# A change to a kernel

A Trainium2 kernel in raw Bass. Each change is traced through the code before it is run; then its result is given, and at the end why.

## The inputs

From the reference program:

~~~python
D_MODEL = 1024
BATCH = 1
SEQ = 512
DEPTH = 1
CHUNK = 64
N_META = 16
Q_BLOCK = 128
EPS = 1e-6
GLA_HEADS = 4
GLA_DK = 64
GLA_DV = 128
GLA_GATE_RANK = 16
GLA_TAU = 16.0
GLA_QK = GLA_HEADS * GLA_DK
GLA_VW = GLA_HEADS * GLA_DV
MLA_HEADS = 4
MLA_Q_RANK = 256
MLA_KV_RANK = 128
MLA_NOPE = 128
MLA_ROPE = 64
MLA_V = 128
MLA_OUT = MLA_HEADS * MLA_V
ROPE_BASE = 10000.0
D_MIX = GLA_VW + MLA_OUT
IN_WIDTHS = (GLA_QK, GLA_QK, GLA_VW, GLA_VW, GLA_GATE_RANK, MLA_Q_RANK, MLA_KV_RANK, MLA_ROPE)
D_IN = sum(IN_WIDTHS)
N_GROUPS = 8
EXPERTS_PER_GROUP = 8
N_EXPERTS = N_GROUPS * EXPERTS_PER_GROUP
TOP_K = 2
D_EXPERT = 512
MOE_BLOCK = 128
HG_HEADS = 8
HG_DK = 64
HG_DV = 64
HG_WIDTH = HG_HEADS * HG_DK
CONV_WIDTH = 512
CONV_K = 3
N_BRANCH = 2
PEER_HEADS = 8
PEER_NKEYS = 128
PEER_N = PEER_NKEYS * PEER_NKEYS
PEER_QDIM = 256
PEER_HALF = PEER_QDIM // 2
PEER_TOPK = 16
PEER_BLOCK = 128
IN_SPLITS = [HG_WIDTH] * 4 + [CONV_WIDTH] * 3 + [N_BRANCH * D_MODEL]
def setup_inputs(seed=0):
    out = dict(first_inputs(seed))
    for name, value in second_inputs(seed + 1).items():
        if name != "x":
            out[name + "_2"] = value
    return out
def setup_inputs(seed=0):
    import zlib
    import numpy as np
    out = dict(_drawn_inputs(seed))
    spreads = {}
    factors = {'mla_q_norm': 4.65,
     'mla_kv_norm': 3.791,
     'router_group_b': 11.61,
     'router_expert_b': 12.656,
     'hg_lb_logits_2': 4.142,
     'hg_out_norm_g_2': 12.171,
     'norm_final_g_2': 23.859,
     'gla_b_a': 3.236,
     'gla_out_norm': 6.238,
     'ffn_norm': 3.574,
     'norm_ffn_g_2': 10.805}
    for name, (base, spread) in spreads.items():
        noise = np.random.default_rng([zlib.crc32(name.encode()), seed]).standard_normal(out[name].shape)
        drawn = base * np.exp(spread * noise) if base else spread * noise
        out[name] = __import__('jax').numpy.asarray(drawn.astype(out[name].dtype))
    for name, factor in factors.items():
        out[name] = (out[name] * factor).astype(out[name].dtype)
    return out
~~~

## The kernel

This version passes the check below. Parts that the changes do not touch are left out, as marked.

~~~python
import math
from contextlib import ExitStack
import numpy as np
import concourse.bass as bass
from concourse import mybir
F32 = mybir.dt.float32
U32 = mybir.dt.uint32
I32 = mybir.dt.int32
ACT = mybir.ActivationFunctionType
ALU = mybir.AluOpType
AX = mybir.AxisListType
P = 128
D = 1024
KD = D // P
# ... lines 15 to 17 left out
NT = SEQ // P
# ... lines 19 to 21 left out
HT = SEQ // 2
FIRST, SECOND = slice(META, META + HT), slice(META + HT, L)
# ... lines 24 to 37 left out
KH = HG_W // P
PEER_H, NKEYS, TOPK = 8, 128, 16
RING = 10
# ... lines 41 to 44 left out
    at = 0
# ... lines 46 to 54 left out
        self.engine, self.sem, self.n = engine, sem, 0
# ... lines 56 to 59 left out
class Core:
    def __init__(self, nc, stack):
        self.nc, self.stack = nc, stack
        self.psum = stack.enter_context(nc.psum_tensor("psum", [P, 8, 512], F32))
        self.sems = []
    def sem(self, name):
        self.sems.append(self.nc.alloc_semaphore(name=name))
        return self.sems[-1]
    def lasting(self, name):
        return self.nc.alloc_semaphore(name="lasting_" + name)
# ... lines 70 to 73 left out
    def sb(self, name, shape, dt=F32):
        return self.stack.enter_context(self.nc.sbuf_tensor("sb_" + name, shape, dt))
# ... lines 76 to 79 left out
        self.core, self.name = core, name
# ... lines 81 to 85 left out
    def sb(self, name, shape, dt=F32):
        return self.stack.enter_context(self.core.nc.sbuf_tensor(f"{self.name}_{name}", shape, dt))
    def sem(self, name):
        return self.core.sem(f"{self.name}_{name}")
# ... lines 90 to 93 left out
        self.rows = core.sb("rows", [P, KD, 512])
# ... lines 95 to 108 left out
    core.h = core.sb("h", [P, KD, L])
    core.y = core.sb("y", [P, KD, SEQ])
    core.ones = core.sb("ones", [P, P])
    core.ident = core.sb("ident", [P, P])
    core.vec = core.sb("vec", [P, VEC_W])
    core.m3 = core.sb("m3", [P, SEQ])
FIRST_TILES = (11, 0, 1, 2, 3, 10, 8, 9, 4, 5, 6, 7)
FIRST_JOBS = ("T11", "T0", "T1", "T2", "T3", "V4", "V0", "V1", "V2", "V3", "MU", "T10", "T8", "T9", "T4", "T5",
# ... lines 117 to 121 left out
def first_mixer(core, A, y):
    nc, ps, vec, ident = core.nc, core.psum, core.vec, core.ident
    PAIRS, NC, HALF = 2, SEQ // CHUNK, L // 2
# ... lines 125 to 161 left out
        p_ps, mx, ex, pn, t_ps, t_out, pv_ps, pv_out = (
            st.sem(n) for n in ("psc", "mx", "ex", "pn", "tp", "to", "pvp", "pvo"))
        w_tile, w_ready, w_used, turns = core.w.tiles, core.w.ready, core.w.summed, core.w.turns
        core.w.turns += len(FIRST_TILES) // U
        at = {name: n for n, name in enumerate(FIRST_JOBS)}
# ... lines 167 to 576 left out
                        dve.scalar_tensor_tensor(out=xn[:, k, c], in0=h[:, k, c], scalar=vec[:, VEC["mix"]][:, k:k + 1],
                                                 in1=n_rs[:, c], op0=ALU.mult, op1=ALU.mult).then_inc(xn_ready, 1)
# ... lines 579 to 683 left out
                def normalize(n):
                    dve.wait_ge(ex, n + 1)
                    step(dve.reciprocal(stat[:, 3, n:n + 1], stat[:, 2, n:n + 1]))
                    c = keys_of(n)
                    dve.tensor_scalar(prob[:, n % 3, 0:c], prob[:, n % 3, 0:c], stat[:, 3, n:n + 1], None, ALU.mult).then_inc(pn, 1)
# ... lines 689 to 694 left out
def route(core, A, y, wr, landed, gathered, T_rows, gates, block_tok, spill):
    nc, ps, ident, h = core.nc, core.psum, core.ident, core.h
    NS = SPILL + 1
# ... lines 698 to 704 left out
        rows = core.w.rows[:].rearrange("p (i b) c -> p i (b c)", b=2)
# ... lines 706 to 717 left out
        ex = st.sb("ex", [P, NS + 1])
# ... lines 719 to 724 left out
        pick, both = room(0, [2, NT, N_EXPERTS]), room(512, [NT, N_EXPERTS])
# ... lines 726 to 954 left out
def experts(core, A, wr, landed, gathered, got, work, T_rows, Y_rows, block_tok, spill):
    nc, ps, ident = core.nc, core.psum, core.ident
    F, RING, PAIRS = D_EXPERT, MOE_RING, N_EXPERTS // 2
# ... lines 958 to 970 left out
        used = [st.sem(n) for n in ("gate", "up", "down")]
# ... lines 972 to 1015 left out
        def result_out(act, u, n, wait):
            act.wait_ge(used[DOWN], n + 1)
            act.wait_ge(stored[u], wait)
            for b in range(2):
                act.activation(yo[:, u, b * 512:(b + 1) * 512], ps[:, 6 + b], ACT.Copy).then_inc(yo_ready, 1)
# ... lines 1021 to 1143 left out
    nc, ps, ident, vec, h, xn = core.nc, core.psum, core.ident, core.vec, core.h, core.y
# ... lines 1145 to 1153 left out
        (weighed, mixed, t_ps, added, squared, gains_ready, summed, plain, inv4, root4) = (
            st.sem(n) for n in ("weighed", "mixed", "tps", "added", "sq", "gains", "sum", "plain", "inv4", "root4"))
# ... lines 1156 to 1205 left out
                def add(i):
                    dve.wait_ge(t_ps, i + 1)
                    dve.tensor_tensor(tile(h, i), tile(h, i), ps[:, 2 * i:2 * i + 2].rearrange("p b (k c) -> p (b k) c", c=P),
                                      ALU.add).then_inc(added, 1)
# ... lines 1210 to 1262 left out
    conv = [A["w_in2b"][part * KH + p] for p in range(KH) for part in (1, 2, 0)]
# ... lines 1264 to 1271 left out
def second_mixer(core, A, ya1, halo):
    nc, ps, vec, ident = core.nc, core.psum, core.vec, core.ident
    NC, NL = SEQ // CHUNK, len(LEVELS) + 1
    with core.stage("mix2") as st:
# ... lines 1276 to 1286 left out
        ga = st.sb("ga", [P, KD, SEQ])
        eb, kd = ga[:, 0:KH], ga[:, KH:KD]
        F = st.sb("F", [P, 2, KH, SEQ])
        Q, K = st.sb("Q", [P, 2, KH, SEQ]), st.sb("K", [P, 2, KH, SEQ])
# ... lines 1291 to 1309 left out
        FQG, GA, CONV, GB, BR, OUT = 0, 12, 20, 32, 40, 48
# ... lines 1311 to 1314 left out
        with nc.Block() as block:
# ... lines 1316 to 1330 left out
            def _(pe):
                def product(n):
                    pe.wait_ge(w_ready[n % U], 16 * (turns + n // U + 1))
                    turn = bank_turn(n)
# ... lines 1335 to 1355 left out
                def updates():
                    pe.wait_ge(kt_out, NT)
                    pe.wait_ge(copied, 2 * KH + NT)
                    for j in range(NC - 1):
                        i, r = j // 2, slice(CHUNK * (j % 2), CHUNK * (j % 2) + CHUNK)
                        for hd in range(HG_H):
                            c = slice(HG_D * hd, HG_D * hd + HG_D)
                            o = slice(HG_D * (hd % 2), HG_D * (hd % 2) + HG_D)
                            at = (j // 2 % 2) * 256 + (hd // 2) * HG_D
                            last = nc.tensor.matmul(ps[o, 2 * (j % 2) + j // 4, at:at + HG_D], kdt[r, i, c], v[r, i, c], start=True, stop=True)
                    last.then_inc(u_ps, 1)
                def level(n, tiles=range(NT)):
# ... lines 1368 to 1372 left out
                    for i in tiles:
# ... lines 1374 to 1377 left out
                        for hd in range(HG_H):
                            r = slice(64 * (hd % 2), 64 * (hd % 2) + 64)
                            kk = K[r, n % 2, hd // 2, c] if n < NL - 1 else k[r, hd // 2, c]
# ... lines 1381 to 1384 left out
                def outputs():
                    pe.wait_ge(s_out, 2 * NL * NT)
                    for p in range(KH):
                        for i in range(NT):
                            for half in range(2):
# ... lines 1390 to 1393 left out
                                for j in (2 * i, 2 * i + 1):
                                    last = nc.tensor.matmul(ps[r, p, j * CHUNK:(j + 1) * CHUNK], state[r, p, j],
                                                            qe[r, p, j * CHUNK:(j + 1) * CHUNK], start=False, stop=j % 2 == 1,
                                                            skip_group_check=True)
                        last.then_inc(o_ps, 1)
                def sums(p):
# ... lines 1400 to 1584 left out
            def _(dve):
# ... lines 1586 to 1646 left out
                for j in range(NC - 1):
                    at = (j // 2 % 2) * 256
# ... lines 1649 to 1689 left out
                for m in range(KD):
# ... lines 1691 to 1693 left out
                    dve.tensor_scalar(xn[:, m, 0:HT], core.h[:, m, FIRST], vec[:, VEC["ffn2"]][:, m:m + 1], None, ALU.mult).then_inc(raw, 1)
# ... lines 1695 to 1697 left out
                dve.sem_inc(next_inv, 1)
# ... lines 1699 to 1701 left out
QUERIES = 2 * PEER_H
# ... lines 1703 to 1722 stand in the diff
    if name == "query":
        return A["w_query"][m % QUERIES]
# ... lines 1725 to 1729 left out
def peer(core, A, late, halo, out):
    nc, ps, ident, h = core.nc, core.psum, core.ident, core.h
    hn = core.y
# ... lines 1733 to 1741 stand in the diff
        q = st.sb("q", [P, 2, HT])
        near = st.sb("near", [P, H, 2, 2 * NKEYS])
# ... lines 1744 to 1748 left out
        square = st.sb("square", [P, 2, K * K])
        cand, cand2, hit = square[:, 0], square[:, 1], square[:].rearrange("p s (a b) -> p s a b", b=K)
# ... lines 1751 to 1762 stand in the diff
        hr = core.w.rows[:].rearrange("p (i b) c -> p i (b c)", b=2)
# ... lines 1764 to 1794 stand in the diff
                def result_out(i):
                    sp.wait_ge(done, i + 1)
# ... lines 1797 to 1812 stand in the diff
                    sp.dma_start(out[NT - 1][:, 512 * c:512 * (c + 1)], res[:, 512 * c:512 * (c + 1)]).then_inc(saved, 16)
                sp.wait_ge(saved, 16 * NT + 16)
            @block.gpsimd
            def _(pool):
                for n in range(NT * PICKS):
                    g, slot = n // K, n % RING
                    i, j = tile_of(g), head_of(g) * K + n % K
# ... lines 1820 to 1826 stand in the diff
            @block.tensor
            def _(pe):
# ... lines 1829 to 1832 left out
                def query(m):
# ... lines 1834 to 1837 left out
                    if m == QUERIES:
                        pe.wait_ge(hn_ready, 1)
                    for k in range(KD):
# ... lines 1841 to 1873 stand in the diff
                                         start=k % 4 == 0, stop=False, skip_group_check=True)
# ... lines 1875 to 1914 left out
                def late_sum():
                    pe.wait_ge(added, KD)
                    pe.wait_ge(late_sq, KD)
# ... lines 1918 to 1945 stand in the diff
                            late_sum()
                        elif name == "conv":
# ... lines 1948 to 1950 left out
                        elif m < OUT:
                            branches(m - BR)
# ... lines 1953 to 1971 stand in the diff
                    n = place_of["query", 2 * r + 1]
# ... lines 1973 to 1975 left out
                    act.activation(q[:].rearrange("p s c -> p (s c)"), ps[:, 4], ACT.Copy).then_inc(q_out, 1)
# ... lines 1977 to 1983 stand in the diff
                    act.wait_ge(w_used[n % U], turns + n // U + 1)
                    if x >= 3:
                        act.wait_ge(conv_done, x // 3)
                    act.activation(conv_c, ps[:, 6, 0:HT], ACT.Copy).then_inc(conv_copied, 1)
                def gate_out(m):
                    n = place_of["late", m]
                    act.wait_ge(w_used[n % U], turns + n // U + 1)
                    act.activation(ga[:, m] if m < KD else gb[:, m - KD], ps[:, 6 + m % 2, 0:HT], ACT.Copy).then_inc(gated, 1)
                def sigmoids(n):
                    act.wait_ge(gated, KD * (n + 1))
                    t, ready = ((ga, sig_a), (gb[:], sig_b))[n]
                    act.activation(t, t, ACT.Sigmoid).then_inc(ready, 1)
# ... lines 1996 to 2022 stand in the diff
                    if i >= 1:
                        act.wait_ge(saved, 16 * i)
                    act.activation(res.rearrange("p (b c) -> p b c", b=2),
                                   ps[:, BANK[i]:BANK[i] + 2], ACT.Square, accum_out=stat[:, i, 0:1]).then_inc(squared, 1)
                    act.wait_ge(meaned, i + 1)
                    act.activation(stat[:, i, 3:4], stat[:, i, 2:3], ACT.Sqrt).then_inc(rooted, 1)
                def last_gelu(x):
# ... lines 2030 to 2042 stand in the diff
                    act.wait_ge(saved, 16 * i)
                    for c in range(2):
                        act.wait_ge(half_sum, c + 1)
                        act.activation(res[:, 512 * c:512 * (c + 1)], ps[:, BANK[i] + c], ACT.Square,
                                       accum_out=tail[:, c:c + 1]).then_inc(half_squared, 1)
# ... lines 2048 to 2090 stand in the diff
                last_squares()
            @block.vector
            def _(dve):
                step = Chain(dve, own)
                dve.tensor_tensor(hn[:, :, 0:HT], hn[:, :, 0:HT], first_rs.unsqueeze(1).to_broadcast([P, KD, HT]), ALU.mult).then_inc(scaled, 1)
# ... lines 2096 to 2107 left out
                def experts_found(g):
# ... lines 2109 to 2113 left out
                    dve.sem_inc(e_in, 1)
                def picks_found(g):
                    i, h = tile_of(g), head_of(g)
                    step(dve.tensor_copy(idf[:], idx[:]))
                    step(dve.tensor_scalar(part[:, 0], pos[:], 4, None, ALU.logical_shift_right))
# ... lines 2119 to 2156 stand in the diff
                    dve.wait_ge(half_squared, 1)
# ... lines 2158 to 2162 left out
                    dve.sem_inc(meaned, 1)
                    dve.wait_ge(rooted, i + 1)
                    for c in range(2):
                        dve.scalar_tensor_tensor(out=res[:, 512 * c:512 * (c + 1)], in0=ps[:, BANK[i] + c],
                                                 scalar=stat[:, i, 3:4], in1=gain[:, 512 * c:512 * (c + 1)],
                                                 op0=ALU.mult, op1=ALU.mult).then_inc(done, 1)
# ... lines 2169 to 2177 stand in the diff
                    step(dve.tensor_scalar(stat[:, i, 1:2], stat[:, i, 0:1], 1.0 / D, EPS, ALU.mult, ALU.add))
                    step(dve.reciprocal(stat[:, i, 2:3], stat[:, i, 1:2]))
                    dve.sem_inc(meaned, 1)
                    dve.wait_ge(rooted, i + 1)
                    for c in range(2):
                        last = dve.scalar_tensor_tensor(out=res[:, 512 * c:512 * (c + 1)], in0=ps[:, BANK[i] + c],
                                                        scalar=stat[:, i, 3:4], in1=gain[:, 512 * c:512 * (c + 1)],
                                                        op0=ALU.mult, op1=ALU.mult)
                    step(last)
                    dve.sem_inc(done, 1)
                def convolved(p):
                    n, w = place_of["conv", 3 * p + 2], core.vec[:, VEC["conv"]]
                    dve.wait_ge(conv_copied, p + 1)
                    dve.wait_ge(w_used[n % U], turns + n // U + 1)
                    dve.tensor_copy(cc[:, 0:2], halo[:, p])
                    step(dve.tensor_tensor(cc[:, 2:], conv_c, ps[:, 7, 0:HT], ALU.mult))
                    step(dve.tensor_scalar(yb1[:, p], cc[:, 2:], w[:, 2 * KH + p:2 * KH + p + 1], None, ALU.mult))
                    for back in (1, 2):
                        tap = (2 - back) * KH + p
                        step(dve.scalar_tensor_tensor(out=yb1[:, p], in0=cc[:, 2 - back:2 - back + HT], scalar=w[:, tap:tap + 1], in1=yb1[:, p],
                                                      op0=ALU.mult, op1=ALU.add))
                    dve.tensor_tensor(yb1[:, p], yb1[:, p], ps[:, 7, HT:], ALU.mult).then_inc(conv_done, 1)
                def merge(m):
                    n = place_of["late", BR + m]
                    if m == 0:
                        dve.wait_ge(sig_a, 1)
                        dve.wait_ge(sig_b, 1)
                    dve.wait_ge(w_used[n % U], turns + n // U + 1)
                    dve.tensor_tensor(ga[:, m], ga[:, m], ps[:, 6 + m % 2, 0:HT], ALU.mult)
                    step(dve.tensor_tensor(gb[:, m], gb[:, m], ps[:, 6 + m % 2, HT:], ALU.mult))
                    dve.tensor_tensor(ga[:, m], ga[:, m], gb[:, m], ALU.add).then_inc(merged, 1)
                def add(m):
                    n = place_of["late", OUT + m]
                    dve.wait_ge(w_used[n % U], turns + n // U + 1)
                    dve.tensor_tensor(h[:, m, SECOND], h[:, m, SECOND], ps[:, 6 + m % 2, 0:HT], ALU.add).then_inc(added, 1)
                def normalize():
                    dve.wait_ge(late_ss, 1)
                    step(dve.tensor_scalar(mean, ps[:, 6, 0:HT], 1.0 / D, EPS, ALU.mult, ALU.add))
                    step(dve.reciprocal(mean, mean))
                    dve.sem_inc(late_inv, 1)
                def normalized():
# ... lines 2219 to 2223 left out
                    dve.sem_inc(hn_ready, 1)
                for g in range(2):
# ... lines 2226 to 2254 stand in the diff
        core = Core(nc, stack)
        core.w = Weights(core)
# ... lines 2257 to 2259 left out
        with core.stage("second") as st:
            late = st.sb("late", [P, 2, KH, HT])
# ... lines 2262 to 2272 left out
def constants():
# ... lines 2274 to 2293 left out
    c["reset_main"] = np.broadcast_to(starts[MAIN], (P, SEQ))
# ... lines 2295 to 2300 stand in the diff
    order = np.zeros(P, np.float32)
    for slot in range(P):
# ... lines 2303 to 2365 left out
~~~

## The check

Each version is built for the chip and then run in the instruction-level simulator with its race detector on. The run must end, and the outputs must be finite and agree with the reference within bounds. A version can fail by a data race, a semaphore race, a deadlock, NaN or inf, wrong values, a read of memory that it has not written, or a refusal by the build. The simulator fills memory that was never written with NaN and refuses most reads of bytes that still belong to an earlier tile. The race detector takes semaphore waits and drains, with what follows from them, as order. Queue order serves between TensorE's matmuls and transposes, except in the row-tile case below; on another engine it does not order a compute instruction's write after an earlier compute instruction's read, whatever the distance. It also counts as data races, when nothing orders them, two engines on one PSUM bank and 32-partition quadrant, reads included; two matmuls from different row tiles of one tiling mode into one bank and quadrant; and two Pool instructions in which different Q7 cores both read or both write the same 16 partitions, the cores being counted from each operand's start partition. A wait on an engine's compute instruction covers its earlier compute instructions. Most reads of SBUF or PSUM bytes last written under another tensor's name are refused, padding included.

## Change 1, to the kernel above

~~~diff
--- before.py
+++ after.py
@@ -1703,20 +1703,24 @@
 GA, GB, BR, OUT = (KD * n for n in range(4))
 LATE = 4 * KD
 JOBS_AT = {}
+FAN, PART = 4, 32
+BATCH = FAN
+BATCHES = NT * PEER_H * TOPK // BATCH
+PER = TOPK // BATCH
 def _jobs():
-    for g in range(10):
-        JOBS_AT.setdefault(8 * g, []).append(("query", 6 + g))
-        if g % 2:
-            JOBS_AT.setdefault(8 * g + 4, []).append(("scores", 3 + g // 2))
+    for r in range(3, PEER_H):
+        JOBS_AT.setdefault(PER * (r - 3), []).append(("query", 2 * r))
+        JOBS_AT.setdefault(PER * (r - 3) + 1, []).append(("query", 2 * r + 1))
+        JOBS_AT.setdefault(PER * (r - 3) + 2, []).append(("scores", r))
     for j in range(3 * KH + LATE):
-        JOBS_AT.setdefault(4 + 7 * j // 4, []).append(("conv", j) if j < 3 * KH else ("late", j - 3 * KH))
-    JOBS_AT.setdefault(82, []).append(("late_sum", 0))
+        JOBS_AT.setdefault(2 + 7 * j // 8, []).append(("conv", j) if j < 3 * KH else ("late", j - 3 * KH))
+    JOBS_AT.setdefault(41, []).append(("late_sum", 0))
     for h in range(PEER_H):
-        JOBS_AT.setdefault(92 + 16 * h, []).append(("query", QUERIES + 2 * h))
-        JOBS_AT.setdefault(96 + 16 * h, []).append(("query", QUERIES + 2 * h + 1))
-        JOBS_AT.setdefault(100 + 16 * h, []).append(("scores", PEER_H + h))
-    for b, job in ((90, ("rows", 2)), (94, ("rows", 3)), (98, ("residual", 2)), (128, ("residual", 3))):
-        JOBS_AT.setdefault(b, []).append(job)
+        JOBS_AT.setdefault(46 + PER * h, []).append(("query", QUERIES + 2 * h))
+        JOBS_AT.setdefault(47 + PER * h, []).append(("query", QUERIES + 2 * h + 1))
+        JOBS_AT.setdefault(48 + PER * h, []).append(("scores", PEER_H + h))
+    JOBS_AT.setdefault(52, []).append(("residual", 2))
+    JOBS_AT.setdefault(76, []).append(("residual", 3))
 _jobs()
 TILES_ORDER = [("query", m) for m in range(2, 6)] + [job for b in sorted(JOBS_AT) for job in JOBS_AT[b] if job[0] in ("query", "conv", "late")]
 def late_weights(A, name, m):
@@ -1733,9 +1737,9 @@
     xn = core.y[:, :, HT:]
     H, K = PEER_H, TOPK
     LOW = -3.0e38
-    PICKS, BATCH, GROUPS = H * K, 2, 2 * NT * PEER_H // 2
-    BATCHES, PER = NT * PICKS // BATCH, K // BATCH
-    DIAGS = 4
+    PICKS, GROUPS = H * K, NT * PEER_H
+    TILE = PICKS // BATCH
+    BLOCKS = 4
     with core.stage("peer") as st:
         ring = st.sb("ring", [P, RING, 2 * D])
         keys = st.sb("keys", [P, 2 * H, NKEYS])
@@ -1751,12 +1755,13 @@
         top, pos = st.sb("top", [P, K]), st.sb("pos", [P, K], U32)
         part, pf = st.sb("part", [P, 2, K], U32), st.sb("pf", [P, 2, K])
         found = st.sb("found", [P, 2, K])
-        which = st.sb("which", [P, K])
         ex, sums = st.sb("ex", [P, 2, K]), st.sb("sums", [P, GROUPS, 2])
+        own_pick = st.sb("own_pick", [P, 2, 2, K])
         pick = st.sb("pick", [P, NT, PICKS], U32)
         gate, dots = st.sb("gate", [P, NT, PICKS]), st.sb("dots", [P, NT, PICKS])
-        acts, mix = st.sb("acts", [P, DIAGS, BATCH]), st.sb("mix", [P, DIAGS, BATCH])
-        diag = st.sb("diag", [P, DIAGS, BATCH, P])
+        acts, mix = st.sb("acts", [P, BLOCKS, BATCH]), st.sb("mix", [P, BLOCKS, BATCH])
+        block_of = st.sb("block", [P, BLOCKS, BATCH, PART])
+        spread = st.sb("spread", [P, PART])
         stat = st.sb("stat", [P, NT, 4])
         cc, conv_c = gb[:, 0:2].rearrange("p k c -> p (k c)")[:, 0:2 + HT], gb[:, 2]
         conv_copied, conv_done = st.sem("convc"), st.sem("convd")
@@ -1764,31 +1769,39 @@
         gain = gb[:, 0:KD // 2].rearrange("p k c -> p (k c)")
         res = late[:, 0].rearrange("p k c -> p (k c)")
         ya1, yb1 = late[:, 0], late[:, 1]
-        ga = hr[:, 2:4].rearrange("p i (k c) -> p (i k) c", c=HT)
+        ga = h[:, :, FIRST]
         sqn = gb
         mean, rs = ya1[:, 0], ya1[:, 1]
         place_of = {job: n for n, job in enumerate(TILES_ORDER)}
         first_keys, first_q, first_rs, _ = first_search(core)
         scaled = st.sem("scaled")
-        BANK = (0, 2, 6, 0)
+        BANK = (0, 2, 0, 2)
+        ROW_BANKS = ((0, 1, 2, 3, 6, 7), (4,), (6, 7), (6, 7))
         (loaded, own, q_out, s_ps, s_out, r_ps, r_out, picked, e_in, e_out, dotted, gelued, mixed, diagonal, spent,
          squared, meaned, rooted, done, saved, gain_in, gated, sig_a, sig_b, merged, added, late_sq, late_ss, late_inv,
          late_root, hn_ready) = (
             st.sem(n) for n in ("ld", "own", "qo", "sp", "so", "rp", "ro", "pick", "ei", "eo", "dot", "gelu", "mix",
                                 "diag", "spent", "sq", "mean", "root", "done", "saved", "gain", "gated", "sga", "sgb", "merged", "added", "lsq", "lss", "linv",
             "lroot", "hn"))
+        which_ready, gate_ready, turned, taken = (st.sem(n) for n in ("which", "gatev", "turned", "taken"))
         landed = [st.sem(f"row{n}") for n in range(RING)]
         half_sum, half_squared = st.sem("hsum"), st.sem("hsq")
         tail = st.sb("tail", [P, 4])
         LAST = BATCHES - 1
+        SQUARES_AT = (47, 2 * TILE + 2, 3 * TILE + 2)
         w_ready, w_used, turns = core.w.ready, core.w.summed, core.w.turns
         def tile_of(g):
-            return 2 * (g // (2 * H)) + g % 2
+            return g // H
         def head_of(g):
-            return g % (2 * H) // 2
+            return g % H
         def place(b):
             g = b // PER
             return tile_of(g), head_of(g) * K + b % PER * BATCH
+        SCORED = [("scores", r) for r in range(3)]
+        for b in range(BATCHES):
+            SCORED += [job for job in JOBS_AT.get(b, ()) if job[0] == "scores"]
+        def turns_before(b):
+            return min(GROUPS, 2 + max(0, (b + PER - 3) // PER))
         with nc.Block() as block:
             @block.sync
             def _(sp):
@@ -1797,16 +1810,17 @@
                     sp.dma_start(out[i], res).then_inc(saved, 16)
                 sp.dma_start(keys[:], A["keys"]).then_inc(loaded, 16)
                 sp.dma_start(io[:], A["iota16"]).then_inc(loaded, 16)
+                sp.dma_start(spread[:], A["spread"]).then_inc(loaded, 16)
                 for n, (name, m) in enumerate(TILES_ORDER):
                     if n >= U:
                         if (name, m) == ("query", QUERIES):
                             sp.wait_ge(hn_ready, 1)
                             sp.dma_start(gain, A["final2_rows"]).then_inc(gain_in, 16)
-                        if (name, m) == ("query", QUERIES + 10):
+                        if (name, m) == ("query", QUERIES + 8):
                             result_out(0)
-                            result_out(1)
                         sp.wait_ge(w_used[n % U], turns + n // U)
                         sp.dma_start(core.w.tiles[:, n % U], late_weights(A, name, m)).then_inc(w_ready[n % U], 16)
+                result_out(1)
                 result_out(2)
                 for c in range(2):
                     sp.wait_ge(done, NT + c)
@@ -1820,7 +1834,7 @@
                     if n % K == 0:
                         pool.wait_ge(picked, g + 1)
                     if n >= RING:
-                        pool.wait_ge(spent, n - RING + 1)
+                        pool.wait_ge(spent, (n - RING) // BATCH + 1)
                     pool.indirect_dma_start(out=ring[:, slot], out_offset=None, in_=A["peer_uv"],
                                             in_offset=bass.IndirectOffsetOnAxis(ap=pick[:, i, j:j + 1], axis=0)
                                             ).then_inc(landed[slot], 16)
@@ -1841,33 +1855,57 @@
                         last = nc.tensor.matmul(ps[:, 4, side * HT:(side + 1) * HT], core.w.tiles[:, u, k],
                                                 hn[:, k, half * HT:(half + 1) * HT], start=k == 0, stop=k == KD - 1)
                     last.then_inc(w_used[u], 1)
-                def scores(r):
+                def scores(r, taken_before):
                     if r == 1:
-                        pe.wait_ge(loaded, 32)
+                        pe.wait_ge(loaded, 48)
                     if r >= 1:
                         pe.wait_ge(q_out, r)
                         pe.wait_ge(s_out, r)
+                    if taken_before:
+                        pe.wait_ge(taken, taken_before)
                     for s in range(2):
                         for i in range(2):
                             qs, ks = (q[:, s], keys[:, 2 * (r % H) + s]) if r else (first_q[:, s], first_keys[:, s])
                             last = nc.tensor.matmul(ps[:, 5, (2 * s + i) * P:(2 * s + i + 1) * P], qs[:, i * P:(i + 1) * P],
                                                     ks, start=True, stop=True)
                     last.then_inc(s_ps, 1)
-                def rows(i, bank):
+                def turn(g, scored, parts=(0, 1)):
+                    if 0 in parts:
+                        pe.wait_ge(s_out, scored)
+                        if g >= 1:
+                            pe.wait_ge(taken, 2 * g)
+                        pe.wait_ge(which_ready, g + 1)
+                    if 1 in parts:
+                        pe.wait_ge(gate_ready, g + 1)
+                    if parts == (1,):
+                        pe.wait_ge(taken, 1)
+                    n0, n1 = parts[0], parts[-1] + 1
+                    for a in range(FAN):
+                        for kk in range(FAN):
+                            o = ps[PART * kk:PART * kk + PART, 5, 0:2 * K].rearrange("p (s c a) -> p s c a", s=2, a=FAN)
+                            src = own_pick[:, g % 2].rearrange("p s (c k) -> p s c k", k=FAN)
+                            last = nc.tensor.matmul(o[:, n0:n1, :, a], ident[:, PART * a:PART * a + PART], src[:, n0:n1, :, kk],
+                                                    start=True, stop=True)
+                    last.then_inc(turned, len(parts))
+                def rows(i, step):
+                    banks = ROW_BANKS[i]
+                    if i >= 2 and step == 0:
+                        pe.wait_ge(hn_ready, 1)
+                        pe.wait_ge(late_inv, 1)
+                    if step >= len(banks):
+                        pe.wait_ge(r_out, 8 * i + step - len(banks) + 1)
+                    a, c = step // 2, step % 2
+                    bank = banks[step % len(banks)]
+                    for k in range(4 * c, 4 * c + 4):
+                        src = hn[:, k, i * P + PART * a:i * P + PART * (a + 1)]
+                        for kk in range(FAN):
+                            last = nc.tensor.matmul(ps[PART * kk:PART * (kk + 1), bank, (k % 4) * P:(k % 4 + 1) * P], src, ident[:],
+                                                    start=True, stop=True)
+                    last.then_inc(r_ps, 1)
+                def residual(i):
                     if i >= 2:
                         pe.wait_ge(hn_ready, 1)
-                        pe.wait_ge(late_inv, 1)
-                    if i == 3:
-                        pe.wait_ge(r_out, 6)
-                    for k in range(KD):
-                        last = nc.tensor.transpose(ps[:, bank + k // 4, (k % 4) * P:(k % 4 + 1) * P],
-                                                   hn[:, k, i * P:(i + 1) * P], ident[:])
-                    last.then_inc(r_ps, 1)
-                def residual(i):
-                    if i == 2:
-                        pe.wait_ge(r_out, 8)
-                    if i == 3:
-                        pe.wait_ge(done, 1)
+                        pe.wait_ge(done, i - 1)
                     for k in range(KD):
                         nc.tensor.matmul(ps[:, BANK[i] + k // 4, (k % 4) * P:(k % 4 + 1) * P],
                                          h[:, k, META + i * P:META + (i + 1) * P], ident[:],
@@ -1918,28 +1956,62 @@
                     for m in range(KD):
                         last = nc.tensor.matmul(ps[:, 6, 0:HT], core.ones[:], sqn[:, m], start=m == 0, stop=m == KD - 1)
                     last.then_inc(late_ss, 1)
-                scores(0)
+                def mixing(b):
+                    i, j = place(b)
+                    pe.wait_ge(diagonal, BATCH * (b + 1))
+                    for c in range(2):
+                        for a in range(FAN):
+                            slot = (b * BATCH + a) % RING
+                            last = nc.tensor.matmul(ps[PART * a:PART * a + PART, BANK[i] + c], block_of[:, b % BLOCKS, a],
+                                                    ring[:, slot, D + 512 * c:D + 512 * (c + 1)],
+                                                    start=False, stop=j + BATCH == PICKS, skip_group_check=True)
+                    last.then_inc(spent, 1)
+                def last_mixing():
+                    i = NT - 1
+                    for a in range(FAN):
+                        pe.wait_ge(diagonal, BATCH * LAST + a + 1)
+                        slot = (LAST * BATCH + a) % RING
+                        for c in range(2):
+                            last = nc.tensor.matmul(ps[PART * a:PART * a + PART, BANK[i] + c], block_of[:, LAST % BLOCKS, a],
+                                                    ring[:, slot, D + 512 * c:D + 512 * (c + 1)],
+                                                    start=False, stop=True, skip_group_check=True)
+                            if a == FAN - 1:
+                                last.then_inc(half_sum, 1)
+                scores(0, 0)
                 pe.wait_ge(scaled, 1)
-                rows(0, 0)
-                rows(1, 2)
+                for step in range(6):
+                    rows(0, step)
                 query(2)
+                turn(0, 1, (0,))
+                turn(0, 1, (1,))
                 query(3)
-                pe.wait_ge(r_out, 4)
+                for step in range(6, 8):
+                    rows(0, step)
+                pe.wait_ge(r_out, 8)
                 residual(0)
                 residual(1)
-                scores(1)
+                turn(1, 1)
+                scores(1, 4)
                 query(4)
                 query(5)
-                scores(2)
+                scores(2, 4)
+                scored = 3
                 for b in range(BATCHES):
-                    i, j = place(b)
+                    if b % PER == 3 and b // PER + 2 < GROUPS:
+                        turn(b // PER + 2, scored)
+                    i = b // TILE
+                    if b % TILE == TILE - 1 and i + 1 < NT:
+                        for step in range(3):
+                            rows(i + 1, step)
+                    if b % TILE == 0 and i >= 1:
+                        for step in range(3, 8):
+                            rows(i, step)
                     for name, m in JOBS_AT.get(b, ()):
                         if name == "query":
                             query(m)
                         elif name == "scores":
-                            scores(m)
-                        elif name == "rows":
-                            rows(m, 6)
+                            scores(m, 2 * turns_before(b))
+                            scored += 1
                         elif name == "residual":
                             residual(m)
                         elif name == "late_sum":
@@ -1953,19 +2025,8 @@
                         else:
                             result(m - OUT)
                     if b < LAST:
-                        pe.wait_ge(diagonal, BATCH * (b + 1))
-                    for x in range(BATCH):
-                        if b == LAST:
-                            pe.wait_ge(diagonal, BATCH * b + x + 1)
-                        slot = (b * BATCH + x) % RING
-                        end = j + x == PICKS - 1
-                        for c in range(2):
-                            last = nc.tensor.matmul(ps[:, BANK[i] + c], diag[:, b % DIAGS, x], ring[:, slot, D + 512 * c:D + 512 * (c + 1)],
-                                                    start=False, stop=end, skip_group_check=True)
-                            if b == LAST and x == BATCH - 1:
-                                last.then_inc(half_sum, 1)
-                        if b < LAST:
-                            last.then_inc(spent, 1)
+                        mixing(b)
+                last_mixing()
             @block.scalar
             def _(act):
                 def query_out(r):
@@ -1977,7 +2038,7 @@
                 def scores_out(r):
                     act.wait_ge(s_ps, r + 1)
                     if r >= H:
-                        act.wait_ge(picked, 2 * (r - H) + 2)
+                        act.wait_ge(picked, r + 1)
                     act.activation(near[:, r % H].rearrange("p s c -> p (s c)"), ps[:, 5], ACT.Copy).then_inc(s_out, 1)
                 def conv_out(x):
                     n = place_of["conv", x]
@@ -1996,27 +2057,32 @@
                 def late_square(m):
                     act.wait_ge(added, m + 1)
                     act.activation(sqn[:, m], h[:, m, SECOND], ACT.Square).then_inc(late_sq, 1)
-                def rows_out(i, bank):
-                    act.wait_ge(r_ps, i + 1)
-                    for c in range(2):
-                        act.activation(hr[:, i, 512 * c:512 * (c + 1)], ps[:, bank + c], ACT.Copy).then_inc(r_out, 1)
+                def rows_out(i, step):
+                    a, c = step // 2, step % 2
+                    if i >= 1:
+                        act.wait_ge(dotted, PICKS * i - FAN + a + 1)
+                    act.wait_ge(r_ps, 8 * i + step + 1)
+                    bank = ROW_BANKS[i][step % len(ROW_BANKS[i])]
+                    act.activation(hr[:, a, 512 * c:512 * (c + 1)], ps[:, bank], ACT.Copy).then_inc(r_out, 1)
                 def exponentials(g):
                     act.wait_ge(e_in, g + 1)
                     act.activation(ex[:, g % 2], ex[:, g % 2], ACT.Exp, accum_out=sums[:, g, 0:1]).then_inc(e_out, 1)
                 def gelu(b):
                     i, j = place(b)
                     act.wait_ge(dotted, BATCH * (b + 1))
-                    if b >= DIAGS:
-                        act.wait_ge(mixed, b - DIAGS + 1)
-                    act.activation(acts[:, b % DIAGS], dots[:, i, j:j + BATCH], ACT.Gelu).then_inc(gelued, 1)
+                    if b >= BLOCKS:
+                        act.wait_ge(mixed, b - BLOCKS + 1)
+                    act.activation(acts[:, b % BLOCKS], dots[:, i, j:j + BATCH], ACT.Gelu).then_inc(gelued, 1)
                 def diagonals(b):
                     act.wait_ge(mixed, b + 1)
-                    if b >= DIAGS:
-                        act.wait_ge(spent, BATCH * (b - DIAGS + 1))
+                    if b == 0:
+                        act.wait_ge(loaded, 48)
+                    if b >= BLOCKS:
+                        act.wait_ge(spent, b - BLOCKS + 1)
                     for x in range(BATCH):
-                        act.activation(diag[:, b % DIAGS, x], ident[:], ACT.Copy, scale=mix[:, b % DIAGS, x:x + 1]).then_inc(diagonal, 1)
+                        act.activation(block_of[:, b % BLOCKS, x], spread[:], ACT.Copy, scale=mix[:, b % BLOCKS, x:x + 1]).then_inc(diagonal, 1)
                 def squares(i):
-                    act.wait_ge(spent, PICKS * (2 * (i // 2) + 2) - (K if i % 2 == 0 else 0))
+                    act.wait_ge(spent, TILE * (i + 1))
                     if i == 0:
                         act.wait_ge(hn_ready, 1)
                         act.wait_ge(gain_in, 16)
@@ -2030,13 +2096,13 @@
                     i, j = place(LAST)
                     act.wait_ge(dotted, BATCH * LAST + x + 1)
                     if x == 0:
-                        act.wait_ge(mixed, LAST - DIAGS + 1)
-                    act.activation(acts[:, LAST % DIAGS, x:x + 1], dots[:, i, j + x:j + x + 1], ACT.Gelu).then_inc(gelued, 1)
+                        act.wait_ge(mixed, LAST - BLOCKS + 1)
+                    act.activation(acts[:, LAST % BLOCKS, x:x + 1], dots[:, i, j + x:j + x + 1], ACT.Gelu).then_inc(gelued, 1)
                 def last_diagonal(x):
                     act.wait_ge(mixed, LAST + x + 1)
                     if x == 0:
-                        act.wait_ge(spent, BATCH * (LAST - DIAGS + 1))
-                    act.activation(diag[:, LAST % DIAGS, x], ident[:], ACT.Copy, scale=mix[:, LAST % DIAGS, x:x + 1]).then_inc(diagonal, 1)
+                        act.wait_ge(spent, LAST - BLOCKS + 1)
+                    act.activation(block_of[:, LAST % BLOCKS, x], spread[:], ACT.Copy, scale=mix[:, LAST % BLOCKS, x:x + 1]).then_inc(diagonal, 1)
                 def last_squares():
                     i = NT - 1
                     act.activation(stat[:, i, 3:4], stat[:, 0, 2:3], ACT.Sqrt)
@@ -2048,43 +2114,49 @@
                     act.wait_ge(meaned, i + 1)
                     act.activation(stat[:, i, 3:4], stat[:, i, 2:3], ACT.Sqrt).then_inc(rooted, 1)
                 scores_out(0)
-                rows_out(0, 0)
-                rows_out(1, 2)
+                for step in range(6):
+                    rows_out(0, step)
                 exponentials(0)
                 query_out(1)
+                for step in range(6, 8):
+                    rows_out(0, step)
                 exponentials(1)
                 scores_out(1)
                 query_out(2)
                 scores_out(2)
                 for b in range(BATCHES):
-                    g, at = b // PER, b % PER
+                    g, at, i = b // PER, b % PER, b // TILE
                     if b >= 1:
                         diagonals(b - 1)
-                    if b < LAST:
-                        gelu(b)
-                    for name, m in JOBS_AT.get(b - 2, ()):
+                    for name, m in JOBS_AT.get(b - 1, ()):
                         if name == "query" and m % 2 == 1:
                             query_out(m // 2)
                         elif name == "scores":
                             scores_out(m)
-                        elif name == "rows":
-                            rows_out(m, 6)
                         elif name == "conv" and m % 3 == 0:
                             conv_out(m)
                         elif name == "late" and m < BR:
                             gate_out(m)
                             if m % KD == KD - 1:
                                 sigmoids(m // KD)
-                    for name, m in JOBS_AT.get(b - 4, ()):
+                    if b % TILE == TILE - 1 and i + 1 < NT:
+                        for step in range(3):
+                            rows_out(i + 1, step)
+                    if b % TILE == 0 and i >= 1:
+                        for step in range(3, 8):
+                            rows_out(i, step)
+                    if b < LAST:
+                        gelu(b)
+                    for name, m in JOBS_AT.get(b - 2, ()):
                         if name == "late" and m >= OUT:
                             late_square(m - OUT)
                         elif name == "late_sum":
                             act.wait_ge(late_inv, 1)
                             act.activation(rs, mean, ACT.Sqrt).then_inc(late_root, 1)
-                    if at == PER // 2 and g + 2 < GROUPS:
+                    if at == 2 and g + 2 < GROUPS:
                         exponentials(g + 2)
-                    if g in (15, 16, 31) and at == 2:
-                        squares({15: 0, 16: 1, 31: 2}[g])
+                    if b in SQUARES_AT:
+                        squares(SQUARES_AT.index(b))
                 for x in range(BATCH):
                     last_gelu(x)
                     last_diagonal(x)
@@ -2119,38 +2191,59 @@
                     step(dve.tensor_scalar(part[:, 1], pos[:], K - 1, None, ALU.bitwise_and))
                     step(dve.tensor_copy(pf[:], part[:]))
                     if g == 0:
-                        dve.wait_ge(loaded, 32)
+                        dve.wait_ge(loaded, 48)
                     flat = hit.rearrange("p s a b -> p (s a) b")
                     step(dve.tensor_tensor(flat, pf[:].rearrange("p s k -> p (s k)").unsqueeze(2).to_broadcast([P, 2 * K, K]),
                                            io[:].unsqueeze(1).to_broadcast([P, 2 * K, K]), ALU.is_equal))
                     step(dve.tensor_tensor(hit, hit, idf[:].unsqueeze(2).to_broadcast([P, 2, K, K]), ALU.mult))
                     step(dve.tensor_reduce(found[:].rearrange("p s k -> p (s k)"), flat, AX.X, ALU.add))
-                    step(dve.scalar_tensor_tensor(out=which[:], in0=found[:, 0], scalar=float(NKEYS), in1=found[:, 1],
-                                                  op0=ALU.mult, op1=ALU.add))
-                    dve.tensor_copy(pick[:, i, h * K:(h + 1) * K], which[:]).then_inc(picked, 1)
+                    if g >= 2:
+                        dve.wait_ge(turned, 2 * (g - 1))
+                    dve.scalar_tensor_tensor(out=own_pick[:, g % 2, 0], in0=found[:, 0], scalar=float(NKEYS), in1=found[:, 1],
+                                             op0=ALU.mult, op1=ALU.add).then_inc(which_ready, 1)
                     dve.wait_ge(e_out, g + 1)
                     step(dve.reciprocal(sums[:, g, 1:2], sums[:, g, 0:1]))
-                    step(dve.tensor_scalar(gate[:, i, h * K:(h + 1) * K], ex[:, g % 2], sums[:, g, 1:2], None, ALU.mult))
+                    dve.tensor_scalar(own_pick[:, g % 2, 1], ex[:, g % 2], sums[:, g, 1:2], None, ALU.mult).then_inc(gate_ready, 1)
+                def picks_taken(g):
+                    i, h = tile_of(g), head_of(g)
+                    dve.wait_ge(turned, 2 * g + 1 if g == 0 else 2 * g + 2)
+                    dve.tensor_copy(pick[:, i, h * K:(h + 1) * K], ps[:, 5, 0:K]).then_inc(picked, 1)
+                    dve.sem_inc(taken, 1)
+                def gates_taken(g):
+                    i, h = tile_of(g), head_of(g)
+                    dve.wait_ge(turned, 2 * g + 2)
+                    dve.tensor_copy(gate[:, i, h * K:(h + 1) * K], ps[:, 5, K:2 * K]).then_inc(taken, 1)
                 def products(b):
                     i, j = place(b)
-                    if b % PER == 0:
-                        dve.wait_ge(r_out, 2 * i + 2)
                     for x in range(BATCH):
                         n = b * BATCH + x
                         if b == LAST and x == 0:
                             mixing(b - 1)
+                        if b % TILE == 0:
+                            dve.wait_ge(r_out, 8 * i + 2 * x + 2)
                         dve.wait_ge(landed[n % RING], 16 * (n // RING + 1))
-                        dve.tensor_tensor_reduce(ring[:, n % RING, 0:D], ring[:, n % RING, 0:D], hr[:, i], 1.0, 0.0, ALU.mult, ALU.add,
+                        dve.tensor_tensor_reduce(ring[:, n % RING, 0:D], ring[:, n % RING, 0:D], hr[:, x], 1.0, 0.0, ALU.mult, ALU.add,
                                                  dots[:, i, j + x:j + x + 1]).then_inc(dotted, 1)
                         if b == LAST:
                             last_mixing(x)
                         elif x == 0 and b >= 1:
                             mixing(b - 1)
+                            evictions(b - 1)
+                def evictions(b):
+                    for name, m in JOBS_AT.get(b, ()):
+                        if name == "conv" and m % 3 == 2:
+                            convolved(m // 3)
+                        elif name == "late" and BR <= m < OUT:
+                            merge(m - BR)
+                        elif name == "late" and m >= OUT:
+                            add(m - OUT)
+                        elif name == "late_sum":
+                            normalize()
                 def last_mixing(x):
                     i, j = place(LAST)
                     dve.wait_ge(gelued, LAST + x + 1)
-                    dve.wait_ge(diagonal, BATCH * (LAST - DIAGS + 1))
-                    dve.tensor_tensor(mix[:, LAST % DIAGS, x:x + 1], acts[:, LAST % DIAGS, x:x + 1], gate[:, i, j + x:j + x + 1],
+                    dve.wait_ge(diagonal, BATCH * (LAST - BLOCKS + 1))
+                    dve.tensor_tensor(mix[:, LAST % BLOCKS, x:x + 1], acts[:, LAST % BLOCKS, x:x + 1], gate[:, i, j + x:j + x + 1],
                                       ALU.mult).then_inc(mixed, 1)
                 def last_finish():
                     i = NT - 1
@@ -2169,9 +2262,11 @@
                 def mixing(b):
                     i, j = place(b)
                     dve.wait_ge(gelued, b + 1)
-                    if b >= DIAGS:
-                        dve.wait_ge(diagonal, BATCH * (b - DIAGS + 1))
-                    dve.tensor_tensor(mix[:, b % DIAGS], acts[:, b % DIAGS], gate[:, i, j:j + BATCH],
+                    if b % PER == 0:
+                        dve.wait_ge(taken, 2 * (b // PER) + 2)
+                    if b >= BLOCKS:
+                        dve.wait_ge(diagonal, BATCH * (b - BLOCKS + 1))
+                    dve.tensor_tensor(mix[:, b % BLOCKS], acts[:, b % BLOCKS], gate[:, i, j:j + BATCH],
                                       ALU.mult).then_inc(mixed, 1)
                 def finish(i):
                     dve.wait_ge(squared, i + 1)
@@ -2226,29 +2321,25 @@
                     keys_found(g)
                     experts_found(g)
                     picks_found(g)
+                    picks_taken(g)
+                    gates_taken(g)
                 for b in range(BATCHES):
                     g, at = b // PER, b % PER
                     products(b)
                     if g + 2 < GROUPS:
-                        if at == 1:
+                        if at == 0:
                             keys_found(g + 2)
-                        elif at == 3:
+                        elif at == 1:
                             experts_found(g + 2)
-                        elif at == 5:
+                        elif at == 2:
                             picks_found(g + 2)
-                    for name, m in JOBS_AT.get(b - 2, ()):
-                        if name == "conv" and m % 3 == 2:
-                            convolved(m // 3)
-                        elif name == "late" and BR <= m < OUT:
-                            merge(m - BR)
-                        elif name == "late" and m >= OUT:
-                            add(m - OUT)
-                        elif name == "late_sum":
-                            normalize()
-                    if ("late_sum", 0) in JOBS_AT.get(b - 5, ()):
+                        else:
+                            picks_taken(g + 2)
+                            gates_taken(g + 2)
+                    if ("late_sum", 0) in JOBS_AT.get(b - 2, ()):
                         normalized()
-                    if g in (15, 16, 31) and at == 3:
-                        finish({15: 0, 16: 1, 31: 2}[g])
+                    if b - 1 in SQUARES_AT:
+                        finish(SQUARES_AT.index(b - 1))
                 last_finish()
 def program(nc, A, out):
     with ExitStack() as stack:
@@ -2295,6 +2386,7 @@
     masks = [(s // (2 * m) == t // (2 * m)) & (s % (2 * m) < m) & (t % (2 * m) >= m) for m in LEVELS] + [s == t]
     c["level_masks"] = np.stack(masks, axis=1).astype(np.uint32)
     c["head_pairs"] = (s // HG_D == t // HG_D).astype(np.float32)
+    c["spread"] = (s % PART == np.arange(PART)[None, :]).astype(np.float32)
     c["iota16"] = np.broadcast_to(np.arange(TOPK, dtype=np.float32), (P, TOPK))
     c["before"] = (s < t).astype(np.float32)
     c["iota128"] = np.broadcast_to(np.arange(P, dtype=np.float32), (P, P))
~~~

### Trace

1. The diff in order.
 - `_jobs`: BATCH goes from 2 to 4. Queries and scores are placed at `PER*(r-3)`, and the "rows" jobs leave the list.
 - Sizes: `GROUPS = NT * PEER_H` (32), `PER` = 4, `TILE` = 32, `BATCHES` = 128.
 - Buffers: `diag` and `which` go. `own_pick`, `block_of` and `spread` come. `ga` moves to `h[:, :, FIRST]`. `hr` holds four blocks of one tile.
 - Semaphores: `which_ready`, `gate_ready`, `turned` and `taken` are new. `spent` now counts batches.
 - Maps: `tile_of(g) = g // H`, `head_of(g) = g % H`.
 - SP loads `spread`, so `loaded` reaches 48. Pool waits on `(n - RING) // BATCH + 1`.
 - PE: `turn` into bank 5, `rows` by step over `ROW_BANKS`, `mixing` with M=32, and a new startup order.
 - ACT and DVE follow, with `picks_taken`, `gates_taken` and `evictions`. `constants` gains `spread`.

2. Does `turn` lay the picks out as the later code reads them? For (a, kk) the product of `ident[:, 32a:32a+32]` with column `c*4+kk` lands on partitions 32kk..32kk+31, column `4c+a`. So partition 32kk+t, column 4c+a holds token 32a+t, pick 4c+kk. `rows` writes token block a onto all four partition groups and `rows_out` copies it to `hr[:, a]`. `products` uses `hr[:, x]` with x = a. `block_of` has weight where p%32 == t, and its product goes to `ps[PART*a:...]`. The layout agrees. K is 128 throughout and output starts are 0/32/64/96, the column-tile starts in the Trainium skill's TensorE page, so no row tiles differ.

3. Accumulation over the residual. In `residual`, `start=k % 4 == 0` clears a bank's bits on all four quadrants, later k fill the other columns, and `mixing` adds with `start=False`. This agrees with the bit rule in the skill's PSUM page.

4. Ring slots, RING=10 and BATCH=4. n=10 waits `spent` 1, n=14 waits 2, and n=511 waits 501//4+1 = 126. Slot n-10 lies in batch (n-10)//4, and that many plus one is the count, so each reuse follows the batch's matmuls. `products(b)` at x=2 needs batch b-2 spent. Its `mixed` was given in `products(b-1)` at x=0, so the ring does not jam in steady state.

5. Bank 5 and `taken`. `picks_taken` issues `tensor_copy(...).then_inc(picked, 1)` and then a bare `dve.sem_inc(taken, 1)`, with no `step` between. For g=0, `turn(0, 1, (1,))` waits `taken` 1 before writing bank 5. Can the write meet the copy's read? The skill's PSUM page warns that an increment on a sequencer instruction does not mark completion of the engine instruction before it. The check's rule that a wait on an engine's compute instruction covers its earlier compute instructions may or may not extend to `sem_inc`. This stays a possible bank race at g=0. For g>=1 the waits ask for 2g, whose last unit comes from the gate copy's own `then_inc`, and that one is sound.

6. Startup on PE: `scores(0, 0)`, six rows steps, `query(2)`, `turn(0,...)` in two parts, `query(3)`, rows steps 6 and 7, `residual(0)`, `residual(1)`, `turn(1, 1)`, and only then `scores(1, 4)`. Group 0 is tile 0, head 0. `scores(0)` feeds it and `scores_out(0)` fills `near[:, 0]`. DVE can give `which_ready` 1, and ACT reaches `exponentials(0)` after rows_out steps 0 to 5. Group 0 completes and `taken` reaches 2.

7. Group 1. Under the old maps g=1 was tile 1, head 0, so `scores(0)` served it also. Under the new maps `tile_of(1) = 0` and `head_of(1) = 1`. What fills `near` for head 1? `scores_out(r)` writes `near[:, r % H]`, so head 1 comes from `scores(1)`, whose `qs` is `q`, made by `query(2)` and `query(3)`. `first_q` serves only r=0.

8. The orders around group 1.
 - PE: `turn(1, 1)` waits `which_ready` 2 and `gate_ready` 2, and stands before `scores(1, 4)`, which also waits `taken` 4.
 - DVE: `which_ready` 2 comes from `picks_found(1)`, after `keys_found(1)` and `experts_found(1)`.
 - ACT: `exponentials(1)`, waiting `e_in` 2, stands before `scores_out(1)`.
 Head 1's scores are produced only after group 1 has been turned, and turning group 1 needs head 1's scores.

9. Could another reading of the groups save it? The other new lines use head = g: `scores_out` for r >= H waits `picked` r+1, which is group r, tile 1 of head r-8. Scores 3 are issued at b=2 and `keys_found(3)` runs at b=4. So group g of the first tile does need scores g, and only the first two groups keep the old order.

10. What does the deciding read wait for? The body of `keys_found` is among the left-out lines. If its wait follows the head (`s_out` at least 2 for g=1), DVE waits on ACT, ACT sits at `exponentials(1)` waiting on DVE, and PE sits at `turn(1, 1)`: a cycle with no exit. If its wait counts g//2+1, DVE reads `near[:, 1]`, which nothing has written. Neither reading gives right values. The retained text works with redefined maps most naturally if it goes by head, which makes the cycle.

11. Remaining places, briefly. `mixing` on DVE waits `taken` 2(b//PER)+2, met in the previous groups. `turn` at b%4 == 3 waits `s_out` for scores already issued, and ACT takes those without needing PE's present turn. Space falls from 4 KiB of `diag` to 2 KiB of `block_of`, plus small tiles. How `s` is shaped for `spread` is left out.

12. Weighing. The order fault at group 1 is certain on every schedule: PE's `turn(1, 1)` precedes `scores(1, 4)`, and ACT's `exponentials(1)` precedes `scores_out(1)`, while group 1 now reads head 1. The likely form is a cycle of waits among PE, ACT and DVE before the batch loop begins. An unwritten read of `near` is the lesser possibility, and the bank 5 race over the bare `sem_inc` is only possible. The forecast is a deadlock.

Verdict before the run: it deadlocks (chance of passing: 4 in 100).

### Result

The version failed with a data race.

~~~text
PsumBankConflict: PSUM bank conflict (core 0): PE WRITE(psum) and the earlier DVE READ(psum) both use PSUM bank 5, partitions 0-31, and nothing orders them: the earlier instruction is DVE instruction #629 and engine PE is only synchronized with DVE instructions through #628.
Prior Instruction I-15002 : DVE TensorCopy wait:S[peer_turned]>=1 out=[dt.uint32@peer_pick_set:[[512, 128], [1, 16]]] in=[dt.float32@psum_set+2560:[[4096, 128], [1, 16]]]  update:S[peer_pick]++1
Current Instruction I-10370 :  PE Matmult wait:S[peer_taken]>=1 out=[dt.float32@psum_set+2576:[[4096, 32], [4, 4]]] in=[dt.float32@peer_own_pick_set+16:[[64, 128], [4, 4]], dt.float32@sb_ident_set:[[128, 128], [1, 32]]] start_tensor_calc=True stop_tensor_calc=True tile_size=(128, 32) tile_position=(0, 0) 
  Fil
~~~

## Trying a fix

Step 5 found this race: DVE #629 is the group 0 pick copy, while PE is only synchronized with DVE through #628; PE should wait on the copy's own `picked`. The startup order from steps 7 and 8 is mended too, as group 1 needs `scores(1)`. The message is cut after `Fil`.

~~~diff
--- before.py
+++ after.py
@@ -1879,5 +1879,5 @@
                         pe.wait_ge(gate_ready, g + 1)
                     if parts == (1,):
-                        pe.wait_ge(taken, 1)
+                        pe.wait_ge(picked, 1)
                     n0, n1 = parts[0], parts[-1] + 1
                     for a in range(FAN):
@@ -1991,6 +1991,6 @@
                 residual(0)
                 residual(1)
-                turn(1, 1)
-                scores(1, 4)
+                scores(1, 2)
+                turn(1, 2)
                 query(4)
                 query(5)
@@ -2121,6 +2121,6 @@
                 for step in range(6, 8):
                     rows_out(0, step)
+                scores_out(1)
                 exponentials(1)
-                scores_out(1)
                 query_out(2)
                 scores_out(2)
~~~

`picked` 1 comes from the copy that reads bank 5, so the gate turn follows it. `scores(1, 2)` waits for both group 0 copies, and `turn(1, 2)` for the score copy of head 1; ACT then serves that copy before the group 1 exponentials. No tile grows. The left-out wait of `keys_found`, likely written for the old group order, and later bank reuse remain the main risks. Chance of passing: 57 in 100.

The patched version deadlocked.

~~~text
DeadlockException: Deadlock detected!
simulate(): machine quiescent with 39 timeline(s) still parked — deadlock:
  core 0 I-12409: parked on DeviceAcquire { device: Engine { engine: PE, component: WAIT_STAGE }, role: OTHER, parts: DeviceParts { mask: 65535, mode: 0 } }
  core 0 I-12409: parked on SemWait { wait: SyncWait { sync_type: semaphore, id: 125, ant_name: Some("peer_diag"), wait_mode: sem_ge_imm, wait_value: Some(268), wait_reg: None }, receive_overhead_ns: 29 }
  core 0 I-12410: parked on DeviceAcquire { device: Engine { engine: PE, component: WAIT_STAGE }, role: OTHER, parts: DeviceParts { mask: 65535, mode: 0 } }
  core 0 I-12411: parked on DeviceAcquire { device: Engine { engine: PE, component: WAIT_STAGE }, role: OTHER, parts: DeviceParts { mask: 65535, mode: 0 } }
[cut]
~~~

### A second try, on top of the first

The first fault is gone: PE passed startup and reached batch 66. A deadlock behind it now shows: `peer_diag` 268 is `BATCH * 67`, the wait of `mixing(66)`. ACT gives it in `diagonals(66)` at b=67, but `SQUARES_AT` puts `squares(1)` at b=66, where ACT waits `meaned` 2. DVE gives that in `finish(1)` at b=67, after `picks_taken(18)`, which waits `turned` 38. PE issues `turn(18)` at b=67, after `mixing(66)`, so the cycle closes. The entry `3 * TILE + 2` makes the same cycle at 98. The entry 47 is clear. Entries of 67 and 99 put the turn and its eviction before the finish; 65 would instead block `exponentials(18)` behind `squares(1)`, while `picks_found(18)` needs it. The message is cut, so the ACT and DVE waits are recounted from the code.

~~~diff
--- before.py
+++ after.py
@@ -1789,5 +1789,5 @@
         tail = st.sb("tail", [P, 4])
         LAST = BATCHES - 1
-        SQUARES_AT = (47, 2 * TILE + 2, 3 * TILE + 2)
+        SQUARES_AT = (47, 2 * TILE + 3, 3 * TILE + 3)
         w_ready, w_used, turns = core.w.ready, core.w.summed, core.w.turns
         def tile_of(g):
~~~

At b=67 ACT has given `diagonals(66)` before its squares, so PE can issue `turn(18)`. DVE then reaches `finish(1)` at b=68, where its last ring slots need `spent` 67, from `mixing(66)`. The same holds at 99 and 100. `residual(3)` at 76 still finds `done` 2. No space or count changes. A later race or wrong value hidden by this stop is the remaining risk. Chance of passing: 75 in 100.

The patched version passed the check.

The runs confirm the `picked` wait and both moved squares together; the startup reorder was never tested alone, so the cycle suspected at group 1 is unproven. The wait of `keys_found` was guessed. The patch cures the race and the deadlock, in the simulator and not run on a chip. It gives up `turn(1, ...)` before `scores(1, ...)` and holds two squares one batch longer. The bare `sem_inc` stays, safe while later waits on `taken` are even.

## Why change 1 failed

The deciding rule is in the skill's PSUM page: semaphore operations run on the sequencer, which waits for earlier instructions to be dispatched, not completed. Disjoint columns of one bank and quadrant still conflict. Before the change the picks went from `which` to `pick` within SBUF, so DVE had no pick copy to read from bank 5.

The second fault has its own rule: each engine takes its waits in program order, so a wait must not stand before work that its own fulfilment needs. ACT's squares hold back its next diagonals until DVE finishes. Before the change the squares stood at `at == 2` and the finish at `at == 3`, ahead of `picks_found` at `at == 5`, and no group needed a PE turn. Now, for `squares(1)` and `squares(2)`, a PE turn and its eviction fall on the fourth batch of the group, between the squares and the finish.

A chip is exposed to the race too: the same page measures TensorE writes against VectorE reads in one bank and quadrant as `PSUM_COLLISION`, disjoint columns included. Whether they overlap on a given run is timing, not run.

The trace in hindsight. Step 5 found the very pair, then left it open: the sequencer increment "may or may not extend". It had just cited the PSUM page's warning, which answers that question. Calling the race "only possible" in step 12 was also wrong, since the check fails any unordered pair whatever the timing.

Step 6 then passed over the place with "`taken` reaches 2". The printed order puts `turn(0, 1, (1,))` before `turn(1, 1)`, so the race is met before any cycle at group 1, and the forecast of a deadlock as the first failure was wrong.

Steps 7 to 10 raise another fault. The cycle rests on the left-out wait in `keys_found`, as step 10 admits, yet step 12 calls its order fault certain. It was not run, since the race came first and the order was mended with it. The patched version has the scores of head 1 before the turn of group 1 on PE, and their copy before the exponentials on ACT, so it passes with the order that the suspicion asks for, which does not prove the cycle.

Step 11 left out `SQUARES_AT`. Laying the ACT, DVE and PE work of batches 66 and 67 side by side, as steps 8 to 10 did for the startup, would have shown the cycle that the second run met.

To carry over. When a change signals that a PSUM bank or a buffer is free with a bare `sem_inc` after the reading instruction, check which instruction carries the increment the next writer waits on. A bare sequencer increment, with no wait on the read and no drain before it, does not show that the read has completed, and in PSUM another engine's write to other columns of the same bank and quadrant needs the order too. When work between engines moves to another batch, retrace each blocking wait beside it, such as the squares, for a cycle.
